# Hybrid block: gated recurrence, top-k attention, gated merge and layer norm

A Trainium2 kernel in raw Bass, and a series of changes to it. Each change is traced through the code, then its result is given.

The kernel walks 31 weight units in four quarters each, and ACT, DVE and the pool engine each run their own `for q in range(4 * NMAIN)` loop whose `side(q)` adds attention, top-k and recurrence work to the projections. PE multiplies into eight PSUM banks, ACT applies activations and exponentials, DVE does elementwise products and scans, and the pool engine prepares low parts, biases and distances. The recurrence runs for two head pairs: `forget`, `near_factors`, `near_products` and `far_products` prepare a pair, and a tree of twelve items, two per quarter from `Q_TREE[p]`, combines it. All ordering between engines comes from counting semaphores such as `f_dve`, `f_act`, `qk_done`, `log_full` and `log_out`. A quarter is only a place in each engine's program, so a wait must be fed by work that its own engine has already issued or that another engine can still reach.

## The inputs

The reference program's inputs, by name, type and shape:

~~~text
x: float32 [1, 512, 1024]
w_in: float32 [1, 1024, 6728]
b_in: float32 [1, 6728]
w_up_a: float32 [1, 512, 1024]
w_up_b: float32 [1, 512, 1024]
w_out: float32 [1, 1024, 1024]
lb_logits: float32 [1, 512]
norm_a_g: float32 [1, 512]
rel_bias: float32 [32, 8]
ln_g: float32 [1, 1024]
ln_b: float32 [1, 1024]
~~~

## The kernel

This version passes the check below. Parts that the changes do not touch are left out, as marked.

~~~python
from contextlib import ExitStack
import numpy as np
import concourse.bass as bass
from concourse import mybir
F32 = mybir.dt.float32
F32R = mybir.dt.float32r
I32 = mybir.dt.int32
ALU = mybir.AluOpType
ACT = mybir.ActivationFunctionType
P = 128
D_MODEL, SEQ, DEPTH = 1024, 512, 1
D_A = D_B = 512
HEADS_A, HEADS_B, HEADS_I = 4, 8, 8
TOPK = min(256, SEQ // 4)
BUCKETS, MAX_DISTANCE = 32, 128
ALPHA = (2 * DEPTH) ** 0.25
LN_EPS, RMS_EPS = 1e-5, 1e-6
KT = D_MODEL // P
TB = SEQ // P
UW = 256
QSCALE = 64 ** -0.5
WSCALE = HEADS_I ** -0.5
NEG = -1e30
TAKEN = -3e38
F_FLOOR = -40.0
SEG = 64
NSEG = SEQ // SEG
LEVELS = (64, 32, 16, 8, 4, 2, 1)
UNITS = ["kiwi", "qi0", "qi1", "zb0", "zb1", "za0", "za1", "qb0", "kb0", "vb0", "qb1", "kb1", "vb1",
         "ia0", "ia1", "fa0", "qa0", "fa1", "qa1", "ga0", "ga1", "ga2", "ga3",
         "gb0", "gb1", "up0", "gb2", "up1", "gb3", "up2", "up3"]
NMAIN = len(UNITS)
NOUT = 4
NU = NMAIN + NOUT
COLUMNS = {"qa": 0, "fa": 512, "ia": 1024, "za": 1536, "qb": 2048, "kb": 2560, "vb": 3072, "zb": 3584,
           "qi": 4096, "ki": 4608, "wi": 4672, "ga": 4680, "gb": 5704}
WKI = 64 + HEADS_I
NPROJ = [sum(not n.startswith("up") for n in UNITS[:u]) for u in range(NMAIN + 1)]
DOTS = [(b, h) for b in range(1, TB) for h in range(HEADS_I)]
ITEMS = [(b, 4 * g + h) for g in range(2) for b in range(TB) for h in range(4)]
GROUPS = [(g, b) for g in range(2) for b in range(TB)]
QK0 = len(DOTS)
TREE0 = QK0 + len(ITEMS)
N_CONSTS = 6
T5W = SEQ + P
TREE = [("diag", 0), ("diag", 1), ("lv", 0), ("128", 0), ("256", 0), ("256", 1),
        ("lv", 1), ("lv", 2), ("lv", 3), ("lv", 4), ("lv", 5), ("lv", 6)]
NTREE = len(TREE)
Q_DOTS = 4 * 3
Q_ITEM = [39 + i if i < 16 else 55 + 2 * (i - 16) // 3 for i in range(len(ITEMS))]
Q_GROUP = [Q_ITEM[4 * n + 3] + 3 for n in range(len(GROUPS))]
Q_TREE = (73, 81)
Q_MERGE = 4 * UNITS.index("gb0")
TURNS = sorted([(q + 1, 0, i) for i, q in enumerate(Q_ITEM)] + [(q, 1, n) for n, q in enumerate(Q_GROUP)])
TURNS = [t[1:] for t in TURNS]
ROUNDS = TOPK // 8
def topk_rounds():
    plan = {}
    for b, first, per in ((1, 17, 2), (2, 25, 2), (3, 33, 1.5)):
        for r in range(ROUNDS):
            plan.setdefault(first + int(r / per), []).append((b, r))
    return plan
def lvl_item(pair, lv):
    return TREE0 + NTREE * pair + TREE.index(("lv", lv))
def hybrid_kernel(nc, x_t, x_tok, w_units, w_kiwi, b_cols, b_ia, b_vb, lb_cols, g_cols, rel_bias,
                  ln_g, ln_b, one_hot, ident, causal, tree_masks, out):
    with ExitStack() as ctx:
        def sb(name, shape, dt=F32, stack=ctx):
            return stack.enter_context(nc.sbuf_tensor(name, shape, dt))
        def sem(name):
            return ctx.enter_context(nc.semaphore(name))
# ... lines 72 to 138 left out
        ps = [ctx.enter_context(nc.psum_tensor(f"bank{i}", [P, 512], F32)) for i in range(8)]
        proj_bank, log_bank, turn_bank, out_bank = ps[0:2], ps[2:4], ps[4:6], ps[6:8]
        up_bank = log_bank + turn_bank
        y_bank = [out_bank + proj_bank, log_bank + turn_bank]
        t5_rep = nc.dram_tensor("t5_rep", [P, HEADS_B, T5W], F32).ap()
        x_in = [sem(f"x_in{k}") for k in range(KT)]
        w_in = [[sem(f"w_in{j}_{a}") for a in range(2)] for j in range(2)]
        early_in, k_twice = sem("early_in"), sem("k_twice")
        consts_in, table_in, rep_out, t5_in = sem("consts_in"), sem("table_in"), sem("rep_out"), sem("t5_in")
        ln_in = sem("ln_in")
        res_in = [sem(f"res_in{t}") for t in range(TB)]
        y_out = sem("y_out")
        table_full, table_done = sem("table_full"), sem("table_done")
        pool_set, bias_q_done = sem("pool_set"), sem("bias_q_done")
        lb_step, lb_exp, dve_step = sem("lb_step"), sem("lb_exp"), sem("dve_step")
        x_hi_done, x_lo_done = sem("x_hi_done"), sem("x_lo_done")
        hi_done, lo_done = sem("hi_done"), sem("lo_done")
        part_done = sem("part_done")
        proj_out = [sem(f"proj_out{j}") for j in range(2)]
        log_full, log_out = sem("log_full"), [sem(f"log_out{j}") for j in range(2)]
        turn_full, turn_out = sem("turn_full"), [sem(f"turn_out{j}") for j in range(2)]
        pv_done, recur_done = sem("pv_done"), sem("recur_done")
        out_out = [sem(f"out_out{j}") for j in range(2)]
        up_out = [sem(f"up_out{j}") for j in range(4)]
        w_idx_done, relu_used, pen_done, topk_step = sem("w_idx_done"), sem("relu_used"), sem("pen_done"), sem("topk_step")
        logit_pre, exp_done, rcp_done = sem("logit_pre"), sem("exp_done"), sem("rcp_done")
        z_sig, gate_a_done = sem("z_sig"), sem("gate_a_done")
        f_dve, f_act, cum_done, k_raw, k_done = (sem(n) for n in ("forget_dve", "forget_act", "cum_done", "k_raw", "k_done"))
        seg_decay, rl_done, near_done = sem("seg_decay"), sem("rl_done"), sem("near_done")
        reset_set, far_f_step, far_f_done, far_done = (sem(n) for n in ("reset_set", "far_f_step", "far_f_done", "far_done"))
        dist_pool, dist_dve = sem("dist_pool"), sem("dist_dve")
        fac_done, qk_done = sem("fac_done"), sem("qk_done")
        sq_done, ln_ms, rms_done, branch_a = (sem(n) for n in ("sq_done", "ln_ms", "rms_done", "branch_a"))
        o_hi_done, o_lo_done = sem("o_hi_done"), sem("o_lo_done")
        mix_part, mix_done, m_hi_done, m_lo_done = (sem(n) for n in ("mix_part", "mix_done", "m_hi_done", "m_lo_done"))
        y_full, y_aggr = sem("y_full"), sem("y_aggr")
        ln_log, ln_rstd, y_done = sem("ln_log"), sem("ln_rstd"), sem("y_done")
        rounds = topk_rounds()
        def unit_width(u):
            return WKI if u < NMAIN and UNITS[u] == "kiwi" else UW
        def raw(u):
            w = unit_width(u)
            return w_raw[:, u % 2, 0:KT * w].rearrange("p (k n) -> p k n", k=KT)
        def split_target(u, over_x, ring):
            if NMAIN <= u < NMAIN + 2:
                c = (u - NMAIN) * UW
                return over_x[:, :, c:c + UW]
            return ring[:, u % 2, :, 0:unit_width(u)]
        def wait_split_target(eng, u):
            gb3, up2, up3 = (UNITS.index(n) for n in ("gb3", "up2", "up3"))
            last = {NMAIN: gb3, NMAIN + 1: gb3, NMAIN + 2: up2, NMAIN + 3: up3}.get(u, u - 2)
            if last >= 0:
                eng.wait_ge(part_done, 2 * last + (2 if last else 1))
        def wait_proj_out(eng, name, i):
            eng.wait_ge(proj_out[i], NPROJ[UNITS.index(name)] + 1)
        def wait_log_out(eng, idx):
            eng.wait_ge(log_out[idx % 2], idx // 2 + 1)
        def wait_turn_out(eng, idx):
            eng.wait_ge(turn_out[idx % 2], idx // 2 + 1)
        def item_turn(i):
            return TURNS.index((0, i))
        def group_turn(n):
            return TURNS.index((1, n))
        def wait_tree_out(eng, p):
            wait_log_out(eng, TREE0 + NTREE * (p + 1) - 2)
            wait_log_out(eng, TREE0 + NTREE * (p + 1) - 1)
        def wait_lvl_multiplied(eng, p, lv):
            eng.wait_ge(log_full, TREE0 + NTREE * p + TREE.index(("lv", lv)) + 1)
        def items_at(q):
            return [i for i in range(len(ITEMS)) if Q_ITEM[i] == q]
        def groups_at(q):
            return [n for n in range(len(GROUPS)) if Q_GROUP[n] == q]
        def rows(h):
            return slice(64 * (h % 2), 64 * (h % 2) + 64)
        def queries(b):
            return slice(b * P, b * P + P)
        def tree_at(q):
            return [(p, n) for p in range(2) for n in range(NTREE) if Q_TREE[p] + n // 2 == q]
        def flat(ap):
            return ap.rearrange("p a t -> p (a t)")
        def groups(tile, h):
            return tile.rearrange("p (n w) -> p n w", w=2 * h)
        def strided(base, dims):
            return bass.AP(base.tensor, base.offset, [list(base.ap[0])] + dims)
        def att_blocks(a, h=None):
            step = SEQ + P
            if h is None:
                return strided(att[:, a, 0, 0:P], [[step, TB], [1, P]])
            return strided(att[:, a, 0, h:P], [[step, TB], [2 * h, 64 // h], [1, h]])
        def z_part(n):
            return (z_b if n < 4 else z_a)[:, n % 4, :]
        def wait_dist(eng, p, lv):
            if lv % 2:
                eng.wait_ge(dist_dve, 3 * p + lv // 2 + 1)
            else:
                eng.wait_ge(dist_pool, 4 * p + lv // 2 + 1)
        def part_out_at(q):
            u, i = (q // 4 - 1, 1) if q % 4 == 0 else (q // 4, 0)
            if u < 0 or q % 2 or not UNITS[u][2:].isdigit():
                return None
            return UNITS[u][:2], 2 * int(UNITS[u][2]) + i
        def merged_at(q):
            part = part_out_at(q)
            return part[1] if part and part[0] == "up" else None
        def level_distance(engine, p, lv):
            h = LEVELS[lv]
            c = groups(flat(cum[:, 2 * p:2 * p + 2, :]), h)
            return engine.tensor_tensor(groups(dec[:, lv % 2, :], h), c,
                                        c[:, :, h - 1:h].broadcast_to([P, 2 * SEQ // (2 * h), 2 * h]), ALU.subtract)
# ... lines 248 to 282 left out
            def split_product(dst, a_hi, a_lo, b_hi, b_lo, first, last):
                nc.tensor.matmul(dst, a_hi, b_hi, start=first, stop=False)
                nc.tensor.matmul(dst, a_hi, b_lo, start=False, stop=False)
                return nc.tensor.matmul(dst, a_lo, b_hi, start=False, stop=last)
            def wait_piece(u, k):
                if k % 2 == 0:
                    pe.wait_ge(lo_done, 4 * u + k // 2 + 1)
                if u == 0:
                    pe.wait_ge(x_lo_done, k + 1)
            def wait_bank(u, i):
                if NPROJ[u]:
                    pe.wait_ge(proj_out[i], NPROJ[u])
# ... lines 295 to 316 left out
            def turn_wi():
                wait_proj_out(pe, "kiwi", 0)
                pe.wait_ge(early_in, 32)
                for t in range(TB):
                    mm = nc.tensor.transpose(proj_bank[1][:, t * HEADS_I:(t + 1) * HEADS_I], k_idx[64:WKI, queries(t)],
                                             id_sb[64:WKI, 64:WKI])
                mm.then_inc(part_done, 1)
# ... lines 324 to 341 left out
            def log_slot(idx):
                if idx >= 2:
                    wait_log_out(pe, idx - 2)
                return log_bank[idx % 2]
# ... lines 346 to 388 left out
            def turn_group(n):
                m = group_turn(n)
                pe.wait_ge(out_out[n % 2], n // 2 + 1)
                wait_turn_out(pe, m - 2)
                for c in range(2):
                    mm = nc.tensor.transpose(turn_bank[m % 2][:, queries(c)], o_tok[:, n % 2, queries(c)], id_sb[:])
                mm.then_inc(turn_full, 1)
# ... lines 396 to 442 left out
            def mean_square(h):
                i = len(TURNS) + h
                pe.wait_ge(sq_done, h + 1)
                wait_turn_out(pe, i - 2)
                nc.tensor.matmul(turn_bank[i % 2][:], ones_sb[:], square[:, h % 2, :], start=True,
                                 stop=True).then_inc(turn_full, 1)
# ... lines 449 to 469 left out
            def t5_table():
                pe.wait_ge(table_in, 32)
                for c in range(2):
                    mm = nc.tensor.matmul(turn_bank[c][0:HEADS_B, 0:T5W // 2], rel_sb[:],
                                          hot_sb[:, c * T5W // 2:(c + 1) * T5W // 2], start=True, stop=True)
                mm.then_inc(table_full, 1)
# ... lines 476 to 509 left out
        def _(act):
            def round_tiles(u, k):
                nc.scalar.activation(split_target(u, x_hi, w_hi)[:, k, :], raw(u)[:, k, :],
                                     ACT.Copy).then_inc(hi_done, 1)
# ... lines 514 to 521 left out
            def leave_bank(u, i):
                name = UNITS[u]
                kind = name[:2]
                if kind in ("vb", "ia", "up") or (name == "kiwi" and i == 1):
                    return
                act.wait_ge(part_done, 2 * u + i + 1)
                tile = 0 if name == "kiwi" else 2 * int(name[2]) + i
                c = 2 * u + i
                func, b_col, scale = ACT.Identity, bias[:, c:c + 1], 1.0
                if kind == "ki":
                    nc.scalar.activation(k_idx[0:WKI, :], proj_bank[0][0:WKI, :], ACT.Identity,
                                         bias=bias[0:WKI, c:c + 1]).then_inc(proj_out[0], 1)
                    nc.scalar.preload_act_table_set("sigmoid_and_others")
                    return
                elif kind == "qi":
                    dst = q_idx[:, tile, :]
                elif kind == "qb":
                    dst, b_col, scale = q_b[:, tile, :], bias_q[:, c:c + 1], QSCALE
                    act.wait_ge(bias_q_done, 1)
                elif kind == "kb":
                    dst = k_b[:, tile, :]
                elif kind in ("zb", "za"):
                    n = 2 * (u - UNITS.index("zb0")) + i
                    if n == 0:
                        act.wait_ge(x_lo_done, KT)
                    nc.scalar.activation(gate_a[:, n, :], proj_bank[i][:], ACT.Sigmoid, bias=b_col).then_inc(z_sig, 1)
                    return
                elif kind in ("fa", "qa"):
                    dst = (cum if kind == "fa" else q_a)[:, tile, :]
                    if name == "fa0" and i == 0:
                        act.wait_ge(pen_done, TB - 1)
                elif kind == "ga":
                    dst = gate_a[:, tile, :]
                    if tile == 0:
                        wait_proj_out(act, "za1", 0)
                        wait_proj_out(act, "za1", 1)
                else:
                    dst, func = g_b[:, tile % 4, :], ACT.Sigmoid
                    if tile == 0:
                        act.wait_ge(branch_a, HEADS_A)
                    elif tile >= 4:
                        act.wait_ge(mix_done, tile - 3)
                nc.scalar.activation(dst, proj_bank[i][:], func, bias=b_col, scale=scale).then_inc(proj_out[i], 1)
            def relu(i):
                b, h = DOTS[i]
                act.wait_ge(log_full, i + 1)
                if i >= 2:
                    act.wait_ge(relu_used, i - 1)
                n = (b + 1) * P
                nc.scalar.activation(relus[:, i % 2, 0:n], log_bank[i % 2][:, 0:n], ACT.Relu,
                                     scale=QSCALE).then_inc(log_out[i % 2], 1)
            def softmax_exp(i):
                b, h = ITEMS[i]
                wait_log_out(act, QK0 + i)
                if i >= 2:
                    act.wait_ge(turn_full, item_turn(i - 2) + 1)
                if i >= 8:
                    act.wait_ge(rcp_done, i // 4 - 1)
                n = (b + 1) * P
                nc.scalar.activation(prob[:, i % 2, 0:n], logit[:, i % 2, 0:n], ACT.Exp,
                                     bias=nmax[:, i % 2:i % 2 + 1], scale=-1.0,
                                     accum_out=prob_sum[:, i // 4 % 2, h % 4:h % 4 + 1]).then_inc(exp_done, 1)
            def forget(p, n):
                act.wait_ge(f_dve, 4 * p + (1, 1, 2, 2, 4)[n])
                if n in (1, 3):
                    act.wait_ge(f_act, 6 * p + (1, 0, 3)[n - 1])
                if n == 0:
                    nc.scalar.activation(dec[:, 0, :], dec[:, 0, :], ACT.Exp).then_inc(f_act, 1)
                elif n == 1:
                    nc.scalar.activation(dec[:, 0, :], dec[:, 0, :], ACT.Ln, bias=1.0).then_inc(f_act, 1)
                elif n == 2:
                    nc.scalar.activation(dec[:, 1, :], dec[:, 1, :], ACT.Exp, scale=-1.0).then_inc(f_act, 1)
                elif n == 3:
                    act.wait_ge(lb_step, 5)
                    for a in range(2):
                        c = slice(a * SEQ, a * SEQ + SEQ)
                        nc.scalar.activation(dec[:, 1, c], dec[:, 1, c], ACT.Ln, bias=1.0,
                                             scale=lb[:, 5, 2 * p + a:2 * p + a + 1]).then_inc(f_act, 1)
                else:
                    if p:
                        act.wait_ge(log_full, TREE0 + NTREE)
                        act.wait_ge(qk_done, 12)
                    nc.scalar.activation(flat(k_a[:]), k_c[:, 1, :], ACT.Exp).then_inc(f_act, 1)
            def near_factors(p):
                act.wait_ge(cum_done, 2 * (p + 1))
                cp = cum[:, 2 * p:2 * p + 2, :]
                if p:
                    act.wait_ge(far_f_done, p)
                    wait_lvl_multiplied(act, 0, 0)
                    act.wait_ge(far_done, 6)
                nc.scalar.activation(far_g[:], cp[:, :, SEG - 1::SEG], ACT.Exp).then_inc(seg_decay, 1)
                nc.scalar.activation(q_r[:], cp, ACT.Exp).then_inc(rl_done, 1)
                wait_dist(act, p, 0)
                nc.scalar.activation(flat(k_l[:]), dec[:, 0, :], ACT.Exp).then_inc(rl_done, 1)
            def level_factors(p, lv):
                wait_dist(act, p, lv)
                h = LEVELS[lv]
                v = groups(dec[:, lv % 2, :], h)
                nc.scalar.activation(v[:, :, h:2 * h], v[:, :, h:2 * h], ACT.Exp).then_inc(fac_done, 1)
                nc.scalar.activation(v[:, :, 0:h], v[:, :, 0:h], ACT.Exp, scale=-1.0).then_inc(fac_done, 1)
            def tree_copy(p, n):
                kind, m = TREE[n]
# ... lines 624 to 639 left out
            def squares(h):
                act.wait_ge(recur_done, h + 1)
                if h >= 2:
                    act.wait_ge(branch_a, h - 1)
                nc.scalar.activation(square[:, h % 2, :], out_bank[h % 2][:], ACT.Square).then_inc(sq_done, 1)
            def inverse_rms(h):
                i = len(TURNS) + h
                act.wait_ge(turn_full, i + 1)
                nc.scalar.activation(square[:, h % 2, :], turn_bank[i % 2][:], ACT.Ln,
                                     bias=eps[:, 0:1]).then_inc(turn_out[i % 2], 1)
                wait_turn_out(act, i)
                nc.scalar.activation(square[:, h % 2, :], square[:, h % 2, :], ACT.Exp,
                                     scale=-0.5).then_inc(rms_done, 1)
            def round_merged(m):
                act.wait_ge(mix_done, m + 1)
                nc.scalar.activation(m_hi[:, m, :], mix[:, m % 2, :], ACT.Copy).then_inc(m_hi_done, 1)
            def side(q):
                for i in range(2 * (q - Q_DOTS), 2 * (q - Q_DOTS) + 2):
                    if 0 <= i < len(DOTS):
                        relu(i)
                for i in items_at(q):
                    softmax_exp(i)
                for p, n in tree_at(q + 1):
                    if TREE[n][0] == "lv" and TREE[n][1]:
                        level_factors(p, TREE[n][1])
                for p in range(2):
                    at = q - Q_TREE[p]
                    if at == -4:
                        forget(p, 0)
                        forget(p, 1)
                    if at == -3:
                        forget(p, 2)
                        forget(p, 3)
                    if at == -2:
                        forget(p, 4)
                        near_factors(p)
                for p, n in tree_at(q):
                    tree_copy(p, n)
                for h in range(HEADS_A):
                    if q == Q_TREE[h // 2] + 7:
                        squares(h)
                    if q == Q_TREE[h // 2] + 8:
                        inverse_rms(h)
            act.dma_start(w_raw[:, 0, 0:KT * WKI], w_kiwi).then_inc(w_in[0][0], 16)
            act.dma_start(bias[:], b_cols).then_inc(early_in, 16)
            act.dma_start(id_sb[:], ident).then_inc(early_in, 16)
            split_hi(0, 0)
# ... lines 687 to 696 left out
            for q in range(4 * NMAIN):
# ... lines 698 to 706 left out
                if q == Q_ITEM[0] - 2:
                    nc.scalar.preload_act_table_set("natural_log_exp_and_others")
                    act.wait_ge(lb_step, 1)
                    nc.scalar.activation(lb[:, 2, :], lb[:, 1, :], ACT.Exp).then_inc(lb_exp, 1)
                if q == Q_MERGE:
                    nc.scalar.preload_act_table_set("sigmoid_and_others")
# ... lines 713 to 731 left out
            for t in range(TB):
                act.wait_ge(y_aggr, t + 1)
                nc.scalar.activation(rstd[:, t, 0:1], aggr[:, t, 1:2], ACT.Ln, bias=eps[:, 1:2]).then_inc(ln_log, 1)
                act.wait_ge(ln_log, t + 1)
                nc.scalar.activation(rstd[:, t, 1:2], rstd[:, t, 0:1], ACT.Exp, scale=-0.5).then_inc(ln_rstd, 1)
        @block.vector
        def _(dve):
            steps = [0]
            def link(ins):
                steps[0] += 1
                ins.then_inc(dve_step, 1)
                dve.wait_ge(dve_step, steps[0])
            def split_x(k):
                dve.wait_ge(x_in[k], 16)
                nc.vector.tensor_copy(x_hi[:, k, :], x_raw[:, k, :]).then_inc(x_hi_done, 1)
                dve.wait_ge(x_hi_done, k + 1)
                nc.vector.tensor_tensor(x_lo[:, k, :], x_raw[:, k, :], x_hi[:, k, :].bitcast(F32),
                                        ALU.subtract).then_inc(x_lo_done, 1)
            def lower_bound():
                nc.vector.tensor_tensor(lb[:, 1, :], lb[:, 0, :], lb[:, 0, :], ALU.subtract).then_inc(lb_step, 1)
                dve.wait_ge(lb_exp, 1)
                nc.vector.reciprocal(lb[:, 3, :], lb[:, 2, :]).then_inc(lb_step, 1)
                dve.wait_ge(lb_step, 2)
                nc.vector.tensor_tensor(lb[:, 4, :], lb[:, 2, :], lb[:, 3, :], ALU.mult).then_inc(lb_step, 1)
                dve.wait_ge(lb_step, 3)
                nc.vector.tensor_tensor(lb[:, 5, :], lb[:, 4, :], lb[:, 4, :], ALU.subtract).then_inc(lb_step, 1)
                dve.wait_ge(lb_step, 4)
                nc.vector.tensor_scalar(lb[:, 6, :], lb[:, 5, :], -1.0, 1.0, ALU.mult, ALU.add).then_inc(lb_step, 1)
            def leave_bank(u, i):
                name = UNITS[u]
                kind = name[:2]
                if kind in ("vb", "ia"):
                    n = int(name[2])
                    c = slice(n * UW, n * UW + UW)
                    if kind == "ia":
                        dve.wait_ge(rep_out, 16)
                    dve.wait_ge(part_done, 2 * u + i + 1)
                    row = (bias_vb if kind == "vb" else bias_ia)[:, c].unsqueeze(1).broadcast_to([P, 2, UW])
                    nc.vector.tensor_tensor((v_b if kind == "vb" else v_a)[:, 2 * i:2 * i + 2, c],
                                            proj_bank[i][:].rearrange("p (t n) -> p t n", t=2), row,
                                            ALU.add).then_inc(proj_out[i], 1)
                elif kind in ("zb", "za"):
                    n = 2 * (u - UNITS.index("zb0")) + i
                    dve.wait_ge(z_sig, n + 1)
                    nc.vector.scalar_tensor_tensor(out=z_part(n), in0=proj_bank[i][:],
                                                   scalar=bias[:, 2 * u + i:2 * u + i + 1], in1=gate_a[:, n, :],
                                                   op0=ALU.add, op1=ALU.mult).then_inc(proj_out[i], 1)
                elif name == "kiwi" and i == 1:
                    dve.wait_ge(part_done, 2 * u + 2)
                    nc.vector.tensor_scalar(
                        w_idx[:], proj_bank[1][:, 0:TB * HEADS_I].rearrange("p (t h) -> p t h", t=TB),
                        WSCALE, None, ALU.mult).then_inc(proj_out[1], 1)
                    nc.vector.tensor_copy(k_idx[64:P, :], k_idx[0:64, :]).then_inc(k_twice, 1)
            def add_score(i):
# ... lines 786 to 803 left out
            def topk_round(b, r):
                link(nc.vector.max(best8[:], score[b][:]))
                link(nc.vector.match_replace(score[b][:], best8[:], score[b][:], TAKEN))
                if r == ROUNDS - 1:
                    nc.vector.tensor_scalar(pen[b][:], score[b][:], TAKEN, NEG, ALU.not_equal,
                                            ALU.mult).then_inc(pen_done, 1)
            def move_probs(i):
                b, h = ITEMS[i]
# ... lines 812 to 828 left out
            def divide_group(n):
# ... lines 830 to 836 left out
                nc.vector.tensor_tensor(o_tok[:, n % 2, :].rearrange("p (h d) -> p h d", h=4),
                                        out_bank[n % 2][:, 0:256].rearrange("p (h d) -> p h d", h=4),
                                        prob_rcp[:, n % 2, :].unsqueeze(2).broadcast_to([P, 4, 64]),
                                        ALU.mult).then_inc(out_out[n % 2], 1)
            def gate_group(n):
                g, b = GROUPS[n]
# ... lines 843 to 849 left out
                nc.vector.tensor_tensor(z, turn_bank[m % 2][:, 0:256].rearrange("p (c t) -> p c t", c=2), z,
                                        ALU.mult).then_inc(turn_out[m % 2], 1)
            def forget(p, n):
                f = flat(cum[:, 2 * p:2 * p + 2, :])
                if n == 0:
                    if p == 0:
                        dve.wait_ge(pv_done, len(ITEMS))
                    else:
                        dve.wait_ge(qk_done, 12)
                    for name in (f"fa{p}", f"qa{p}"):
                        wait_proj_out(dve, name, 0)
                        wait_proj_out(dve, name, 1)
                    nc.vector.scalar_tensor_tensor(out=dec[:, 0, :], in0=f, scalar=-1.0, in1=f, op0=ALU.mult,
                                                   op1=ALU.min).then_inc(f_dve, 1)
                    nc.vector.tensor_scalar(dec[:, 1, :], f, F_FLOOR, None, ALU.max).then_inc(f_dve, 1)
                else:
                    if p:
                        dve.wait_ge(log_full, TREE0 + NTREE)
                    log_sig = k_c[:, 0, :]
                    dve.wait_ge(f_act, 6 * p + 2)
                    nc.vector.scalar_tensor_tensor(out=log_sig, in0=f, scalar=0.0, in1=dec[:, 0, :], op0=ALU.min,
                                                   op1=ALU.subtract).then_inc(f_dve, 1)
                    dve.wait_ge(f_dve, 4 * p + 3)
                    nc.vector.tensor_tensor(k_c[:, 1, :], log_sig, f, ALU.subtract).then_inc(f_dve, 1)
                    dve.wait_ge(f_dve, 4 * p + 4)
                    dve.wait_ge(f_act, 6 * p + 5)
                    link(nc.vector.tensor_tensor(log_sig, log_sig, dec[:, 1, :], ALU.add))
                    dve.wait_ge(reset_set, 2)
                    for a in range(2):
                        nc.vector.tensor_tensor_scan(cum[:, 2 * p + a, :], reset[:], log_sig[:, a * SEQ:a * SEQ + SEQ],
                                                     0.0, ALU.mult, ALU.add).then_inc(cum_done, 1)
            def near_products(p):
                dve.wait_ge(rl_done, 2 * p + 2)
                dve.wait_ge(k_done, 2 * (p + 1))
                nc.vector.tensor_tensor(q_r[:], q_r[:], q_a[:, 2 * p:2 * p + 2, :], ALU.mult).then_inc(near_done, 1)
                nc.vector.tensor_tensor(k_l[:], k_l[:], k_a[:], ALU.mult).then_inc(near_done, 1)
            def far_products(p):
                dve.wait_ge(near_done, 2 * p + 2)
                dve.wait_ge(far_f_done, p + 1)
                if p:
                    dve.wait_ge(log_full, TREE0 + NTREE)
                for kind, (src, quad0) in enumerate(((k_l, 0), (q_r, 2))):
                    for a in range(2):
                        s4 = src[:, a, :].rearrange("p (b s t) -> p b s t", b=2, t=SEG)[:, :, quad0:quad0 + 2, :]
                        f4 = far_f[:, kind, a, :].rearrange("p (b s) -> p b s", b=2)
                        nc.vector.tensor_tensor(far[:, kind, a, :].rearrange("p (b s t) -> p b s t", b=2, t=SEG), s4,
                                                f4.unsqueeze(3).broadcast_to([P, 2, 2, SEG]),
                                                ALU.mult).then_inc(far_done, 1)
                for kind, (src, half) in enumerate(((k_l, 0), (q_r, 256)), 2):
                    s4 = src[:, :, half:half + 256].rearrange("p a (s t) -> p a s t", t=SEG)
                    nc.vector.tensor_tensor(far[:, kind, :, :].rearrange("p a (s t) -> p a s t", t=SEG), s4,
                                            far_f[:, kind, :, :].unsqueeze(3).broadcast_to([P, 2, 4, SEG]),
                                            ALU.mult).then_inc(far_done, 1)
            def distance(p, lv):
                if lv > 1:
                    dve.wait_ge(qk_done, 2 * (6 * p + lv - 2))
                level_distance(nc.vector, p, lv).then_inc(dist_dve, 1)
            def level_products(p, lv):
# ... lines 908 to 915 left out
                nc.vector.tensor_tensor(flat(q_c[:, ring]).rearrange("p (n t) -> p n t", t=h), v[:, :, h:2 * h],
                                        q[:, :, h:2 * h], ALU.mult).then_inc(qk_done, 1)
                nc.vector.tensor_tensor(groups(k_c[:, ring, :], h)[:, :, 0:h], v[:, :, 0:h], k[:, :, 0:h],
                                        ALU.mult).then_inc(qk_done, 1)
            def tree_place(p, n):
                kind, m = TREE[n]
# ... lines 922 to 944 left out
            def link_level(p, lv):
                wait_log_out(dve, TREE0 + NTREE * p + TREE.index(("lv", lv - 1)))
            def gate_branch_a(h):
# ... lines 948 to 954 left out
                nc.vector.scalar_tensor_tensor(out=z_a[:, h, :], in0=root, scalar=g_a[:, h:h + 1], in1=z_a[:, h, :],
                                               op0=ALU.mult, op1=ALU.mult).then_inc(branch_a, 1)
            def split_branches(j):
                z = z_a if j < 2 else z_b
# ... lines 959 to 963 left out
            def merge(m):
# ... lines 965 to 972 left out
                mx, gb = mix[:, m % 2, :], g_b[:, m % 4, :]
                nc.vector.tensor_tensor(mx, up_bank[fa][:], gate_a[:, m, :], ALU.mult).then_inc(up_out[fa], 1)
                nc.vector.tensor_tensor(gb, up_bank[fb][:], gb, ALU.mult).then_inc(up_out[fb], 1)
                dve.wait_ge(up_out[fa], m // 2 + 1)
                dve.wait_ge(up_out[fb], m // 2 + 1)
                nc.vector.tensor_tensor(mx, mx, gb, ALU.add).then_inc(mix_done, 1)
                dve.wait_ge(m_hi_done, m + 1)
                nc.vector.tensor_tensor(m_lo[:, m, :], mx, m_hi[:, m, :].bitcast(F32),
# ... lines 981 to 988 left out
            def side(q):
# ... lines 990 to 997 left out
                for n in groups_at(q):
                    divide_group(n)
                for i in items_at(q - 1):
                    move_probs(i)
                for n in groups_at(q):
                    gate_group(n)
                for i in items_at(q):
                    logits(i)
                for b, r in rounds.get(q, ()):
                    topk_round(b, r)
                for p in range(2):
                    at = q - Q_TREE[p]
                    if at == -4:
                        forget(p, 0)
                    if at == -3:
                        forget(p, 1)
                    if at == -1:
                        near_products(p)
                    if at == 0:
                        far_products(p)
                    if at == 0:
                        distance(p, 1)
                    if at == 2:
                        level_products(p, 1)
                        distance(p, 3)
                        level_products(p, 2)
                    if at == 3:
                        level_products(p, 3)
                        distance(p, 5)
                        level_products(p, 4)
                    if at == 4:
# ... lines 1029 to 1042 left out
            dve.wait_ge(early_in, 32)
            nc.vector.tensor_scalar(bias_q[:], bias[:], QSCALE, None, ALU.mult).then_inc(bias_q_done, 1)
            for q in range(4 * NMAIN):
                side(q)
# ... lines 1047 to 1056 left out
            for t in range(TB):
# ... lines 1058 to 1062 left out
                for c in (slice(0, 512), slice(512, 1024)):
# ... lines 1064 to 1066 left out
                    nc.vector.scalar_tensor_tensor(out=y, in0=y, scalar=rstd[:, t, 1:2], in1=ln_gb[:, 1, c],
                                                   op0=ALU.mult, op1=ALU.add).then_inc(y_done, 1)
        @block.gpsimd
        def _(pool):
            nc.gpsimd.memset(ones_sb[:], 1.0 / P)
            nc.gpsimd.memset(eps[:, 0:1], RMS_EPS)
            nc.gpsimd.memset(eps[:, 1:2], LN_EPS).then_inc(pool_set, 1)
            def split_lo(u, j):
                pool.wait_ge(hi_done, 2 * u + j // 2 + 1)
                k = slice(2 * j, 2 * j + 2)
                nc.gpsimd.tensor_tensor(split_target(u, x_lo, w_lo)[:, k, :], raw(u)[:, k, :],
                                        split_target(u, x_hi, w_hi)[:, k, :].bitcast(F32),
                                        ALU.subtract).then_inc(lo_done, 1)
            def bias_and_penalty(i):
                b, h = ITEMS[i]
                if i == 0:
                    pool.wait_ge(t5_in, 16)
                    pool.wait_ge(consts_in, 16 * N_CONSTS)
                if h == 0 and b:
                    pool.wait_ge(pen_done, b)
                if i >= 2:
                    pool.wait_ge(exp_done, i - 1)
                n = (b + 1) * P
                nc.gpsimd.tensor_tensor(logit[:, i % 2, 0:n], t5[:, h, SEQ - n:SEQ], pen[b][:] if b else causal_sb[:],
                                        ALU.add).then_inc(logit_pre, 1)
            def make_reset():
                pool.wait_ge(pv_done, len(ITEMS))
                nc.gpsimd.memset(far_f[:], 1.0)
                nc.gpsimd.memset(reset[:], 1.0).then_inc(reset_set, 1)
                pool.wait_ge(reset_set, 1)
                nc.gpsimd.memset(reset[:, 0:SEQ:SEG], 0.0).then_inc(reset_set, 1)
            def finish_k(p):
                pool.wait_ge(f_act, 6 * p + 6)
                pool.wait_ge(lb_step, 5)
                for a in range(2):
                    nc.gpsimd.tensor_scalar(k_a[:, a, :], k_a[:, a, :], lb[:, 6, 2 * p + a:2 * p + a + 1], None,
                                            ALU.mult).then_inc(k_done, 1)
            def end_distance(p):
                pool.wait_ge(cum_done, 2 * (p + 1))
                c = flat(cum[:, 2 * p:2 * p + 2, :]).rearrange("p (s t) -> p s t", t=SEG)
                nc.gpsimd.tensor_tensor(dec[:, 0, :].rearrange("p (s t) -> p s t", t=SEG),
                                        c[:, :, SEG - 1:SEG].broadcast_to([P, 2 * NSEG, SEG]), c,
                                        ALU.subtract).then_inc(dist_pool, 1)
            def far_factors(p):
                pool.wait_ge(seg_decay, p + 1)
                if p:
                    pool.wait_ge(far_done, 6)
                n = 7 * p
                g = far_g
                for dst, src in ((far_f[:, 0, :, 0:4:2], g[:, :, 1:8:4]), (far_f[:, 1, :, 1:4:2], g[:, :, 2:8:4]),
                                 (far_f[:, 2, :, 2:3], g[:, :, 3:4]), (far_f[:, 3, :, 1:2], g[:, :, 4:5])):
                    n += 1
                    nc.gpsimd.tensor_copy(dst, src).then_inc(far_f_step, 1)
                for dst, x, y in ((far_f[:, 2, :, 1:2], far_f[:, 2, :, 2:3], g[:, :, 2:3]),
                                  (far_f[:, 3, :, 2:3], far_f[:, 3, :, 1:2], g[:, :, 5:6]),
                                  (far_f[:, 2, :, 0:1], far_f[:, 2, :, 1:2], g[:, :, 1:2])):
                    pool.wait_ge(far_f_step, n)
                    n += 1
                    nc.gpsimd.tensor_tensor(dst, x, y, ALU.mult).then_inc(far_f_step, 1)
                pool.wait_ge(far_f_step, n)
                nc.gpsimd.tensor_tensor(far_f[:, 3, :, 3:4], far_f[:, 3, :, 2:3], g[:, :, 6:7],
                                        ALU.mult).then_inc(far_f_done, 1)
            def distance(p, lv):
                if lv == 2:
                    pool.wait_ge(rl_done, 2 * p + 2)
                else:
                    pool.wait_ge(qk_done, 2 * (6 * p + lv - 2))
                level_distance(nc.gpsimd, p, lv).then_inc(dist_pool, 1)
            def side(q):
                j = q % 4
                u = q // 4 + 1
                if u >= 2:
                    for piece in ((0,), (1, 2), (3,), ())[j]:
                        split_lo(u, piece)
                if q == Q_ITEM[0] - 1:
                    bias_and_penalty(0)
                    bias_and_penalty(1)
                for i in items_at(q):
                    if i + 2 < len(ITEMS):
                        bias_and_penalty(i + 2)
                if q == Q_TREE[0] - 5:
                    make_reset()
                for p in range(2):
                    at = q - Q_TREE[p]
                    if at == -2:
                        end_distance(p)
                        finish_k(p)
                        far_factors(p)
                    if at == 1:
                        distance(p, 2)
                    if at == 2:
                        distance(p, 4)
                    if at == 3:
                        distance(p, 6)
            for u in (0, 1):
                for j in range(4):
                    split_lo(u, j)
            for q in range(4 * NMAIN):
                side(q)
# ... lines 1166 to 1177 left out
def tree_level_masks():
    key, n = np.arange(P)[:, None], np.arange(64)[None, :]
    return np.stack([(key // (2 * h) == n // h) & (key % (2 * h) < h) for h in LEVELS], 1).astype(np.int32)
def kernel(**inputs):
# ... lines 1182 to 1185 left out
    def unit(rows_by_tile):
        return rows_by_tile.reshape(KT, P, -1).transpose(1, 0, 2).reshape(P, -1)
# ... lines 1188 to 1215 left out
    args = [nc.dram_tensor(f"in_{k}", v.shape, mybir.dt.from_np(v.dtype), kind="ExternalInput").ap()
            for k, v in arrays.items()]
    out = nc.dram_tensor("out_0", (TB, P, D_MODEL), F32, kind="ExternalOutput").ap()
# ... lines 1219 to 1222 left out
~~~

## The check

Each version is built for the chip and then run in the instruction-level simulator with its race detector on. The run must end, and the outputs must be finite and agree with the reference within bounds. A version can fail by a data race (a PSUM bank conflict among them), a semaphore race, a deadlock, NaN or inf, wrong values, a read of memory that it has not written, or a refusal by the build. The simulator fills memory that was never written with NaN and refuses most reads of bytes that still belong to an earlier tile.

## Change 1, to the kernel above

This one passes the check and is taken as given; some later changes start from it.

~~~diff
--- before.py
+++ after.py
@@ -49,7 +49,7 @@
 Q_DOTS = 4 * 3
 Q_ITEM = [39 + i if i < 16 else 55 + 2 * (i - 16) // 3 for i in range(len(ITEMS))]
 Q_GROUP = [Q_ITEM[4 * n + 3] + 3 for n in range(len(GROUPS))]
-Q_TREE = (73, 81)
+Q_TREE = (73, 83)
 Q_MERGE = 4 * UNITS.index("gb0")
 TURNS = sorted([(q + 1, 0, i) for i, q in enumerate(Q_ITEM)] + [(q, 1, n) for n, q in enumerate(Q_GROUP)])
 TURNS = [t[1:] for t in TURNS]
@@ -150,7 +150,7 @@
         y_out = sem("y_out")
         table_full, table_done = sem("table_full"), sem("table_done")
         pool_set, bias_q_done = sem("pool_set"), sem("bias_q_done")
-        lb_step, lb_exp, dve_step = sem("lb_step"), sem("lb_exp"), sem("dve_step")
+        lb_step, lb_exp, lb_log, dve_step = (sem(n) for n in ("lb_step", "lb_exp", "lb_log", "dve_step"))
         x_hi_done, x_lo_done = sem("x_hi_done"), sem("x_lo_done")
         hi_done, lo_done = sem("hi_done"), sem("lo_done")
         part_done = sem("part_done")
@@ -163,7 +163,7 @@
         w_idx_done, relu_used, pen_done, topk_step = sem("w_idx_done"), sem("relu_used"), sem("pen_done"), sem("topk_step")
         logit_pre, exp_done, rcp_done = sem("logit_pre"), sem("exp_done"), sem("rcp_done")
         z_sig, gate_a_done = sem("z_sig"), sem("gate_a_done")
-        f_dve, f_act, cum_done, k_raw, k_done = (sem(n) for n in ("forget_dve", "forget_act", "cum_done", "k_raw", "k_done"))
+        f_dve, f_act, cum_done, k_done = (sem(n) for n in ("forget_dve", "forget_act", "cum_done", "k_done"))
         seg_decay, rl_done, near_done = sem("seg_decay"), sem("rl_done"), sem("near_done")
         reset_set, far_f_step, far_f_done, far_done = (sem(n) for n in ("reset_set", "far_f_step", "far_f_done", "far_done"))
         dist_pool, dist_dve = sem("dist_pool"), sem("dist_dve")
@@ -584,15 +584,18 @@
             def forget(p, n):
                 act.wait_ge(f_dve, 4 * p + (1, 1, 2, 2, 4)[n])
                 if n in (1, 3):
-                    act.wait_ge(f_act, 6 * p + (1, 0, 3)[n - 1])
+                    act.wait_ge(f_act, 5 * p + (1, 0, 3)[n - 1])
                 if n == 0:
+                    if p == 0:
+                        act.wait_ge(lb_step, 4)
+                        nc.scalar.activation(lb[:, 6, :], lb[:, 5, :], ACT.Ln, bias=1.0, scale=-1.0).then_inc(lb_log, 1)
                     nc.scalar.activation(dec[:, 0, :], dec[:, 0, :], ACT.Exp).then_inc(f_act, 1)
                 elif n == 1:
                     nc.scalar.activation(dec[:, 0, :], dec[:, 0, :], ACT.Ln, bias=1.0).then_inc(f_act, 1)
                 elif n == 2:
                     nc.scalar.activation(dec[:, 1, :], dec[:, 1, :], ACT.Exp, scale=-1.0).then_inc(f_act, 1)
                 elif n == 3:
-                    act.wait_ge(lb_step, 5)
+                    act.wait_ge(lb_log, 1)
                     for a in range(2):
                         c = slice(a * SEQ, a * SEQ + SEQ)
                         nc.scalar.activation(dec[:, 1, c], dec[:, 1, c], ACT.Ln, bias=1.0,
@@ -601,7 +604,9 @@
                     if p:
                         act.wait_ge(log_full, TREE0 + NTREE)
                         act.wait_ge(qk_done, 12)
-                    nc.scalar.activation(flat(k_a[:]), k_c[:, 1, :], ACT.Exp).then_inc(f_act, 1)
+                    for a in range(2):
+                        nc.scalar.activation(k_a[:, a, :], k_c[:, 1, a * SEQ:a * SEQ + SEQ], ACT.Exp,
+                                             bias=lb[:, 6, 2 * p + a:2 * p + a + 1]).then_inc(k_done, 1)
             def near_factors(p):
                 act.wait_ge(cum_done, 2 * (p + 1))
                 cp = cum[:, 2 * p:2 * p + 2, :]
@@ -664,13 +669,13 @@
                         level_factors(p, TREE[n][1])
                 for p in range(2):
                     at = q - Q_TREE[p]
-                    if at == -4:
+                    if at == -5:
                         forget(p, 0)
                         forget(p, 1)
-                    if at == -3:
+                    if at == -4:
                         forget(p, 2)
                         forget(p, 3)
-                    if at == -2:
+                    if at == -3:
                         forget(p, 4)
                         near_factors(p)
                 for p, n in tree_at(q):
@@ -872,7 +877,7 @@
                     dve.wait_ge(f_dve, 4 * p + 3)
                     nc.vector.tensor_tensor(k_c[:, 1, :], log_sig, f, ALU.subtract).then_inc(f_dve, 1)
                     dve.wait_ge(f_dve, 4 * p + 4)
-                    dve.wait_ge(f_act, 6 * p + 5)
+                    dve.wait_ge(f_act, 5 * p + 5)
                     link(nc.vector.tensor_tensor(log_sig, log_sig, dec[:, 1, :], ALU.add))
                     dve.wait_ge(reset_set, 2)
                     for a in range(2):
@@ -1007,13 +1012,13 @@
                     topk_round(b, r)
                 for p in range(2):
                     at = q - Q_TREE[p]
+                    if at == -5:
+                        forget(p, 0)
                     if at == -4:
-                        forget(p, 0)
-                    if at == -3:
                         forget(p, 1)
+                    if at == -2:
+                        near_products(p)
                     if at == -1:
-                        near_products(p)
-                    if at == 0:
                         far_products(p)
                     if at == 0:
                         distance(p, 1)
@@ -1095,12 +1100,6 @@
                 nc.gpsimd.memset(reset[:], 1.0).then_inc(reset_set, 1)
                 pool.wait_ge(reset_set, 1)
                 nc.gpsimd.memset(reset[:, 0:SEQ:SEG], 0.0).then_inc(reset_set, 1)
-            def finish_k(p):
-                pool.wait_ge(f_act, 6 * p + 6)
-                pool.wait_ge(lb_step, 5)
-                for a in range(2):
-                    nc.gpsimd.tensor_scalar(k_a[:, a, :], k_a[:, a, :], lb[:, 6, 2 * p + a:2 * p + a + 1], None,
-                                            ALU.mult).then_inc(k_done, 1)
             def end_distance(p):
                 pool.wait_ge(cum_done, 2 * (p + 1))
                 c = flat(cum[:, 2 * p:2 * p + 2, :]).rearrange("p (s t) -> p s t", t=SEG)
@@ -1144,13 +1143,12 @@
                 for i in items_at(q):
                     if i + 2 < len(ITEMS):
                         bias_and_penalty(i + 2)
-                if q == Q_TREE[0] - 5:
+                if q == Q_TREE[0] - 6:
                     make_reset()
                 for p in range(2):
                     at = q - Q_TREE[p]
-                    if at == -2:
+                    if at == -3:
                         end_distance(p)
-                        finish_k(p)
                         far_factors(p)
                     if at == 1:
                         distance(p, 2)
~~~

## Change 2, on top of change 1

~~~diff
--- before.py
+++ after.py
@@ -49,7 +49,7 @@
 Q_DOTS = 4 * 3
 Q_ITEM = [39 + i if i < 16 else 55 + 2 * (i - 16) // 3 for i in range(len(ITEMS))]
 Q_GROUP = [Q_ITEM[4 * n + 3] + 3 for n in range(len(GROUPS))]
-Q_TREE = (73, 83)
+Q_TREE = (74, 82)
 Q_MERGE = 4 * UNITS.index("gb0")
 TURNS = sorted([(q + 1, 0, i) for i, q in enumerate(Q_ITEM)] + [(q, 1, n) for n, q in enumerate(Q_GROUP)])
 TURNS = [t[1:] for t in TURNS]
@@ -761,7 +761,6 @@
                 dve.wait_ge(lb_step, 3)
                 nc.vector.tensor_tensor(lb[:, 5, :], lb[:, 4, :], lb[:, 4, :], ALU.subtract).then_inc(lb_step, 1)
                 dve.wait_ge(lb_step, 4)
-                nc.vector.tensor_scalar(lb[:, 6, :], lb[:, 5, :], -1.0, 1.0, ALU.mult, ALU.add).then_inc(lb_step, 1)
             def leave_bank(u, i):
                 name = UNITS[u]
                 kind = name[:2]
@@ -871,7 +870,7 @@
                     if p:
                         dve.wait_ge(log_full, TREE0 + NTREE)
                     log_sig = k_c[:, 0, :]
-                    dve.wait_ge(f_act, 6 * p + 2)
+                    dve.wait_ge(f_act, 5 * p + 2)
                     nc.vector.scalar_tensor_tensor(out=log_sig, in0=f, scalar=0.0, in1=dec[:, 0, :], op0=ALU.min,
                                                    op1=ALU.subtract).then_inc(f_dve, 1)
                     dve.wait_ge(f_dve, 4 * p + 3)
~~~

The trees move to quarters 74 and 82, DVE's write of lb[:, 6, :] is dropped, and one f_act wait becomes 5 * p + 2. Two things are to be checked: whether no remaining wait needs a fifth lb_step increment, and whether the qk_done increments that DVE's forget(1, 0) awaits all come from level_products calls earlier in DVE's program order.

`lower_bound` now makes four `lb_step` increments, ending with `lb[:, 5, :]`. The waits on it are 2, 3 and 4 on DVE, and 1 and 4 on ACT. `forget(p, 3)` waits on `lb_log`, so the dropped fifth increment is not asked for.

DVE's `forget(1, 0)` stands at quarter 82 - 5 = 77 and runs `dve.wait_ge(qk_done, 12)`. Each `level_products` call adds two. Pair 0 calls levels 1 and 2 at 74 + 2 = 76, and levels 3 and 4 at 77, where `for p in range(2)` takes it first. That makes eight.

The missing four belong to levels 5 and 6. ACT makes their factors for tree items 10 and 11 through `tree_at(q + 1)`, at quarter 78, and DVE's `if at == 4:` is also 78. DVE holds at 77 for increments behind its own wait. ACT's `forget(1, 0)`, at 77 too, waits for `f_dve` 5; pair 0 gave 4, and the fifth follows DVE's wait. Neither reaches 78, so the circle is closed.

Verdict: it deadlocks.

Result: the version deadlocked.

~~~text
DeadlockException: Deadlock detected!
simulate(): machine quiescent with 7 timeline(s) still parked — deadlock:
  Core 0: DVE waits for an instruction of its own.
  Core 0: DVE is stuck at I-4296 (EventSemaphore, just before kernel.py:866): qk_done (Sem176) is 8 and must be >= 12. DVE I-4310 (TensorTensor, kernel.py:920) would add 1, but comes 11 instructions after this wait, on the same engine; 15 more instructions would add to it.
  Core 0: SP is stuck at I-130 (DMACopy, kernel.py:259): lo_done (Sem135) is 84 and must be >= 88. PL I-4919 (TensorTensor, kernel.py:1081) would add 1, but comes 10 instructions after I-4903, where PL is stuck; 55 more instructions would add to it.
[cut]
~~~

## Change 3, on top of change 1

~~~diff
--- before.py
+++ after.py
@@ -49,7 +49,7 @@
 Q_DOTS = 4 * 3
 Q_ITEM = [39 + i if i < 16 else 55 + 2 * (i - 16) // 3 for i in range(len(ITEMS))]
 Q_GROUP = [Q_ITEM[4 * n + 3] + 3 for n in range(len(GROUPS))]
-Q_TREE = (73, 83)
+Q_TREE = (74, 83)
 Q_MERGE = 4 * UNITS.index("gb0")
 TURNS = sorted([(q + 1, 0, i) for i, q in enumerate(Q_ITEM)] + [(q, 1, n) for n, q in enumerate(Q_GROUP)])
 TURNS = [t[1:] for t in TURNS]
@@ -669,13 +669,13 @@
                         level_factors(p, TREE[n][1])
                 for p in range(2):
                     at = q - Q_TREE[p]
-                    if at == -5:
+                    if at == -4:
                         forget(p, 0)
                         forget(p, 1)
-                    if at == -4:
+                    if at == -3:
                         forget(p, 2)
                         forget(p, 3)
-                    if at == -3:
+                    if at == -2:
                         forget(p, 4)
                         near_factors(p)
                 for p, n in tree_at(q):
@@ -761,7 +761,6 @@
                 dve.wait_ge(lb_step, 3)
                 nc.vector.tensor_tensor(lb[:, 5, :], lb[:, 4, :], lb[:, 4, :], ALU.subtract).then_inc(lb_step, 1)
                 dve.wait_ge(lb_step, 4)
-                nc.vector.tensor_scalar(lb[:, 6, :], lb[:, 5, :], -1.0, 1.0, ALU.mult, ALU.add).then_inc(lb_step, 1)
             def leave_bank(u, i):
                 name = UNITS[u]
                 kind = name[:2]
@@ -871,7 +870,7 @@
                     if p:
                         dve.wait_ge(log_full, TREE0 + NTREE)
                     log_sig = k_c[:, 0, :]
-                    dve.wait_ge(f_act, 6 * p + 2)
+                    dve.wait_ge(f_act, 5 * p + 2)
                     nc.vector.scalar_tensor_tensor(out=log_sig, in0=f, scalar=0.0, in1=dec[:, 0, :], op0=ALU.min,
                                                    op1=ALU.subtract).then_inc(f_dve, 1)
                     dve.wait_ge(f_dve, 4 * p + 3)
~~~

The first tree moves to quarter 74, ACT's forget and near_factors run a quarter later, DVE's lb[:, 6, :] write goes, and one f_act wait becomes 5 * p + 2. Two things are to be checked: whether DVE's forget(1, 0) follows every level_products call its qk_done wait counts, and whether DVE's forget(p, 1) can await ACT's later-quarter f_act increments without a cycle.

DVE's `forget(1, 0)` stands at 83 - 5 = 78 and waits for `qk_done` 12, two for each of six `level_products` calls. Pair 0 issues levels 1 and 2 at 76, levels 3 and 4 at 77, and its `if at == 4:` branch falls at 78. The loop takes p = 0 first, so that branch precedes the wait. The passing kernel at the top has the same wait at 81 - 4 = 77 = 73 + 4, so the calls are complete by that branch.

DVE's `forget(p, 1)` runs at 70 and 79 and waits for `f_act` 5p + 2, then 5p + 5. ACT supplies these from `forget(p, 0)` to `forget(p, 3)`, at 70 and 71, then 79 and 80. Those stages need `f_dve` 4p + 1 and 4p + 2, which DVE issued a quarter earlier, besides `lb_step` 4 and ACT's own counts. Between 79 and 80 ACT has `tree_copy` calls for items 10 and 11, but these are `lv` items, for which `tree_copy` returns at once without a wait. DVE has already taken `log_full` at TREE0 + NTREE, so those products exist. `forget(p, 4)`, which needs `f_dve` 4p + 4, comes later.

Verdict: it passes the check.

Result: the version passed the check.

## Change 4, on top of change 3

~~~diff
--- before.py
+++ after.py
@@ -49,7 +49,7 @@
 Q_DOTS = 4 * 3
 Q_ITEM = [39 + i if i < 16 else 55 + 2 * (i - 16) // 3 for i in range(len(ITEMS))]
 Q_GROUP = [Q_ITEM[4 * n + 3] + 3 for n in range(len(GROUPS))]
-Q_TREE = (74, 83)
+Q_TREE = (73, 81)
 Q_MERGE = 4 * UNITS.index("gb0")
 TURNS = sorted([(q + 1, 0, i) for i, q in enumerate(Q_ITEM)] + [(q, 1, n) for n, q in enumerate(Q_GROUP)])
 TURNS = [t[1:] for t in TURNS]
~~~

Q_TREE goes from (74, 83) to (73, 81), leaving eight quarters between the two trees with the stage offsets unchanged. Two things are to be checked: whether log_full can reach TREE0 + NTREE without DVE work placed after its forget(1, 1), and whether the level_products calls behind DVE's qk_done wait of 12 in forget(1, 0) all precede that wait.

`log_full` counts pair 0's twelve items; the last two, levels 5 and 6, use products that DVE makes in `if at == 4:`, quarter 73 + 4 = 77. `forget(1, 1)` is at 81 - 4 = 77 as well, and `for p in range(2)` takes pair 0 first, so those products stand ahead of it. This line is reached only after `forget(1, 0)`, which decides.

`forget(1, 0)` stands at 81 - 5 = 76, where pair 0 is at 3. `level_products` adds two to `qk_done` per call: levels 1 and 2 at 75, levels 3 and 4 at 76, eight in all. `distance(0, 5)` is itself issued in that branch, with `level_products(p, 4)` alone after it, so levels 5 and 6 fall in 77.

`dve.wait_ge(qk_done, 12)` therefore asks for four increments from DVE instructions queued behind it. The Trainium skill's TensorE page states that DVE's queue is strict FIFO, so they cannot overtake. ACT's `forget(1, 0)` at 77 waits for `f_dve` 5, with 4 given, and the pool's `end_distance(1)` at 78 for `cum_done` 4. Both follow DVE, and none moves.

Verdict: it deadlocks.

Result: the version deadlocked.

~~~text
DeadlockException: Deadlock detected!
simulate(): machine quiescent with 7 timeline(s) still parked — deadlock:
  Core 0: DVE waits for an instruction of its own.
  Core 0: DVE is stuck at I-4296 (EventSemaphore, just before kernel.py:866): qk_done (Sem176) is 8 and must be >= 12. DVE I-4310 (TensorTensor, kernel.py:920) would add 1, but comes 11 instructions after this wait, on the same engine; 15 more instructions would add to it.
  Core 0: ACT is stuck at I-3347 (Activation, kernel.py:592): forget_dve (Sem162) is 4 and must be >= 5. DVE I-4298 (TensorScalarPtr, kernel.py:866) would add 1, but comes 2 instructions after I-4296, where DVE is stuck; 3 more instructions would add to it.
[cut]
~~~
